# A change to a kernel

A Trainium2 kernel in raw Bass. Each change is traced through the code before it is run; then its result is given, and at the end why.

## The inputs

From the reference program:

~~~python
D_MODEL = 1024
BATCH = 1
SEQ = 512
DEPTH = 1
DEC_BATCH = 8
DEC_SEQ = 8
PAST_LEN = 1024
PAGE_SIZE = 128
POOL_WIDTH = D_MODEL // 2
POOL_WINDOWS = (2, 4, 8, 16)
POOL_GROUPS = len(POOL_WINDOWS)
POOL_GROUP_WIDTH = POOL_WIDTH // POOL_GROUPS
POOL_STATE = max(POOL_WINDOWS) - 1
HEAD_DIM = 64
N_HEADS = (D_MODEL - POOL_WIDTH) // HEAD_DIM
N_KV = 2
REP = N_HEADS // N_KV
NSA_WIDTH = N_HEADS * HEAD_DIM
KV_WIDTH = N_KV * HEAD_DIM
L_CMP = 32
STRIDE = 16
L_SEL = 64
TOP_N = 16
WINDOW = 512
N_BUCKETS = 32
MAX_DIST = 128
D_FF = ((8 * D_MODEL // 3 + 127) // 128) * 128
IN_WIDTH = POOL_WIDTH + NSA_WIDTH + 6 * KV_WIDTH + 3 * N_HEADS
ALPHA = (2.0 * DEPTH) ** 0.25
BETA = (8.0 * DEPTH) ** -0.25
Q_BLOCK = 64
LN_EPS = 1e-5
NEG = -1e30
kernel_name = "hymba_pool_nsa_macaron_decode_step"
~~~

The reference program's inputs, by name, type and shape:

~~~text
x_prompt: float32 [1, 512, 1024]
x_sample: float32 [8, 8, 1024]
c_prompt: float32 [1, 1024]
c_sample: float32 [8, 1024]
cache_k_cmp: float32 [1, 80, 128, 2, 64]
cache_v_cmp: float32 [1, 80, 128, 2, 64]
cache_k_slc: float32 [1, 80, 128, 2, 64]
cache_v_slc: float32 [1, 80, 128, 2, 64]
page_table: int32 [8, 8]
state_k_win: float32 [1, 8, 512, 2, 64]
state_v_win: float32 [1, 8, 512, 2, 64]
state_pool: float32 [1, 8, 15, 512]
w_ada: float32 [1, 1024, 9216]
b_ada: float32 [1, 9216]
ln_gain: float32 [1, 3, 1024]
ln_bias: float32 [1, 3, 1024]
w_ffn1_in: float32 [1, 1024, 5632]
w_ffn1_out: float32 [1, 2816, 1024]
w_ffn2_in: float32 [1, 1024, 5632]
w_ffn2_out: float32 [1, 2816, 1024]
w_in: float32 [1, 1024, 1816]
w_phi_k1: float32 [1, 2048, 64]
w_phi_k2: float32 [1, 64, 64]
w_phi_v1: float32 [1, 2048, 64]
w_phi_v2: float32 [1, 64, 64]
cmp_pos: float32 [1, 32, 64]
w_pool: float32 [1, 4, 128, 128]
pool_scale: float32 [1, 512]
w_out: float32 [1, 1024, 1024]
rel_bias: float32 [8, 32]
~~~

## The kernel

This version passes the check below. Parts that the changes do not touch are left out, as marked.

~~~python
from contextlib import ExitStack
import numpy as np
import concourse.bass as bass
from concourse import mybir
F32 = mybir.dt.float32
F32R = mybir.dt.float32r
I32 = mybir.dt.int32
ALU = mybir.AluOpType
ACT = mybir.ActivationFunctionType
AX = mybir.AxisListType
P = 128
D = 1024
KT = D // P
TP = 512
NB = 8
NI = 8
TS = NB * NI
# ... lines 18 to 23 stand in the diff
PAST, PAGE = 1024, 128
NPG = PAST // PAGE
WIN = 512
LC, STR = 32, 16
CP = (TP - LC) // STR + 1
# ... lines 29 to 33 left out
ALPHA = 2.0 ** 0.25
# ... lines 35 to 38 left out
QSC = -(DH ** -0.5)
EOFF = 128
BTW = EOFF + PAST + NI
# ... lines 42 to 50 stand in the diff
    CH0[_n], SL0[_n] = _c, tuple(_s)
    _c, _s = _c + _k, [_s[0] + _a, _s[1] + _b]
NCHUNK = _c
PV_BADA, PV_G, PV_B, PV_PS = 0, 72, 96, 120
PV_N = 124
SHIFT = (0, 24, 48)
SCALE = (8, 32, 56)
GATE = (16, 40, 64)
ACOL = 256
ADA_PRE, ADA_IN, ADA_OUT = 8, FT, 36 - 8 - FT
# ... lines 61 to 66 left out
def build(nc, x_prompt, x_sample, c_prompt, c_sample, cache_k_cmp, cache_v_cmp, cache_k_slc, cache_v_slc,
# ... lines 68 to 73 left out
    with ExitStack() as ctx:
        def sb(name, shape, dt=F32, where=ctx):
            return where.enter_context(nc.sbuf_tensor(name, shape, dt))
        def sem(name):
            return ctx.enter_context(nc.semaphore(name))
        XT = sb("XT", [P, KT, T])
        RAW = sb("RAW", [P, 2, WCH])
        WH = sb("WH", [P, 2, WCH], F32R)
        WL = sb("WL", [P, 2, WCH], F32R)
        AW = sb("AW", [P, 2, WCH])
        ADA = sb("ADA", [P, 72, NC])
        PV = sb("PV", [P, PV_N])
        CT = sb("CT", [P, KT, 32])
        SEL = sb("SEL", [P, NC])
        IDN = sb("IDN", [P, P])
        ONE = sb("ONE", [P, P])
        EPSC = sb("EPSC", [P, 1])
        IX = sb("IX", [1, NB * NPG], I32)
        T2 = sb("T2", [P, 2, T])
        RSUM = sb("RSUM", [P, P])
        COV = sb("COV", [P, NBLK])
        JV = sb("JV", [P, NBLK - 3])
# ... lines 96 to 101 stand in the diff
        HH = sb("HH", [P, FT, T], F32R, over)
        HL = sb("HL", [P, FT, T], F32R, over)
        over.close()
        AR2N, AR1N = 2 * KT * T, 2 * FT * T
        AR2 = sb("AR2", [P, AR2N])
        AR1 = sb("AR1", [P, AR1N])
# ... lines 108 to 120 left out
        ps = ctx.enter_context(nc.psum_tensor("ps", [P, 8, 512], F32))
# ... lines 122 to 126 left out
        chunk_mm = sem("chunk_mm")
        slot_free = [sem("slot_free0"), sem("slot_free1")]
# ... lines 129 to 143 left out
        ct_ready = sem("ct_ready")
        pv_t = sem("pv_t")
        x_t = sem("x_t")
# ... lines 147 to 159 stand in the diff
        us_ready = sem("us_ready")
# ... lines 161 to 170 stand in the diff
            return ap.rearrange("p (h t) -> p h t", h=2)
        def tile_at(tensor, m):
            return tensor[:, ds(m, 1), :].rearrange("p a (h t) -> p (a h) t", h=2)
        def load_chunk(sp, n, slot, parts):
            sp.wait_ge(split_done, n + 1)
            for dst, src in parts:
                sp.dma_start(dst, src).then_inc(raw_full[slot], 16)
# ... lines 178 to 191 left out
        def lo(dve, n, slot):
            dve.wait_ge(hi_done, n + 1)
            nc.vector.tensor_tensor(WL[:, slot, :], RAW[:, slot, :], WH[:, slot, :].bitcast(F32),
                                    ALU.subtract).then_inc(split_done, 1)
        def first_pair(pe, ph, made):
            pe.wait_ge(split_done, CH0[ph] + 1 + 3)
            for s in range(2):
                pe.wait_ge(slot_free[s], SL0[ph][s] + 1)
            for k in range(KT):
                pe.wait_ge(u_split, made + k + 1)
                for s in range(2):
                    w = (CH0[ph] + s) % 2
                    for q, (W, R) in enumerate(((WH, UH), (WH, UL), (WL, UH))):
                        for h in range(2):
                            mm = nc.tensor.matmul(ps[:, 2 * s + h, 0:HT], W[:, w, k * P:(k + 1) * P],
                                                  R[:, k, h * HT:(h + 1) * HT], start=(k == 0 and q == 0),
# ... lines 208 to 216 stand in the diff
                    for h in range(2):
                        mm = nc.tensor.matmul(ps[:, 2 * uslot + h, 0:HT], W[:, wslot, k * P:(k + 1) * P],
                                              R[:, k0 + k, h * HT:(h + 1) * HT],
                                              start=(first and k == 0 and q == 0),
                                              stop=(last and k == nk - 1 and q == 2))
            mm.then_inc(chunk_mm, 1)
        def next_chunk(ph, j):
            names = [q[0] for q in PHASES if q[1]]
            sizes = {q[0]: q[1] for q in PHASES}
            if j + 1 < sizes[ph]:
                return ph, j + 1
            i = names.index(ph) + 1
            return (names[i], 0) if i < len(names) else None
        def split_args(ph, j, it=None, per=0):
            n = CH0[ph] + j
            slot = n % 2
            k = (j - (slot - CH0[ph]) % 2) // 2
            full = landed(ph, slot, k)
            if it is not None:
                n = n + it * per
                full = full + it * (16 * DMAS[ph] * (per // 2))
            return n, slot, full
        AFTER = ("ffn1_in", "w_in", "ffn2_in")
        UCNT = (0, 1, 3)
        def mod_dve(m, i):
            buf = T2[:, m % 2, :]
# ... lines 243 to 252 left out
            nc.vector.tensor_tensor(us, us, sh, ALU.add).then_inc(u32_ready, 1)
        def mod_lo(dve, m, i):
            dve.wait_ge(uh_done, KT * UCNT[i] + m + 1)
            nc.vector.tensor_tensor(UL[:, m, :], T2[:, m % 2, :], UH[:, m, :].bitcast(F32),
                                    ALU.subtract).then_inc(u_split, 1)
# ... lines 258 to 329 stand in the diff
                xs = XT[:, m, TP:T].rearrange("p (b t) -> p b t", b=NB)
                us = T2[:, m % 2, TP:T].rearrange("p (b t) -> p b t", b=NB)
                sc = ADA[:, SCALE[mod] + m, 1:NC].unsqueeze(2).to_broadcast([P, NB, NI])
                sh = ADA[:, SHIFT[mod] + m, 1:NC].unsqueeze(2).to_broadcast([P, NB, NI])
# ... lines 334 to 342 stand in the diff
            buf = T2[:, 0, :]
            nc.vector.tensor_tensor(buf[:, 0:HT].unsqueeze(1), ps[:, 2 * s:2 * s + 1, 0:HT],
                                    g[:, :, 0:1].to_broadcast([P, 1, HT]), ALU.mult)
            nc.vector.tensor_tensor(buf[:, HT:TP].unsqueeze(1), ps[:, 2 * s + 1:2 * s + 2, 0:TP - HT],
                                    g[:, :, 0:1].to_broadcast([P, 1, TP - HT]), ALU.mult)
            nc.vector.tensor_tensor(buf[:, TP:T].rearrange("p (b t) -> p b t", b=NB),
                                    ps[:, 2 * s + 1, TP - HT:HT].rearrange("p (b t) -> p b t", b=NB),
                                    g[:, 0, 1:NC].unsqueeze(2).to_broadcast([P, NB, NI]),
                                    ALU.mult).then_inc(slot_free[s], 1)
            nc.vector.drain()
            nc.vector.scalar_tensor_tensor(out=XT[:, ds(m, 1), :], in0=XT[:, ds(m, 1), :], scalar=ALPHA,
                                           in1=buf.unsqueeze(1), op0=ALU.mult, op1=ALU.add)
            nc.vector.drain()
            nc.vector.tensor_tensor(RS[:, :].unsqueeze(1), RS[:, :].unsqueeze(1), XT[:, ds(m, 1), :], ALU.add)
        def ffn_pe(pe, i):
# ... lines 358 to 376 left out
            pe.wait_ge(hl_done, FT * i + 1)
            def out_body(it, ada):
                for s in range(2):
                    pe.wait_ge(slot_free[s], SL0[b][s] + 1 + it)
                    k0 = 0
                    n = it * 2 + (s + ADA_PRE + ADA_IN)
                    for c, nk in enumerate(OUTK):
                        j = 3 * s + c
                        product(pe, CH0[b] + it * 6 + j, (CH0[b] + j) % 2, s, k0, nk, HH, HL, c == 0, c == 2)
                        k0 += nk
                        if ada and c < 2:
# ... lines 388 to 398 stand in the diff
                in_act(act, i, a, 0, j, split_args(a, j + 1) if j else None)
            with act.Fori(1, FT // 2 - 1) as it:
                for j in range(4):
                    in_act(act, i, a, it, j, split_args(a, j + 1, it, 4))
# ... lines 403 to 407 left out
            with act.Fori(0, KT // 2 - 1) as it:
                for j in range(6):
                    hi(act, *split_args(b, j + 1, it, 6))
                    if i == 1 and j % 3 == 1:
                        ada_copy(act, it * 2 + (j // 3 + ADA_PRE + ADA_IN), j // 3, 1)
            for j in range(6):
# ... lines 414 to 419 stand in the diff
            if i == 1 and j == 2:
                ada_copy(act, it * 2 + ADA_PRE, 0, 1)
            f = it * 2 + j // 2
            if j % 2 == 0:
                act.wait_ge(chunk_mm, CH0[a] + it * 4 + (j + 3))
                nc.scalar.activation(tok2(MU[:, :]), psv(0), ACT.Silu).then_inc(slot_free[0], 1)
            else:
                act.wait_ge(slot_free[1], SL0[a][1] + 2 + it * 2 + j // 2)
                nc.scalar.activation(HH[:, ds(f, 1), :], T2[:, 0, :].unsqueeze(1), ACT.Copy).then_inc(hh_done, 1)
# ... lines 429 to 442 left out
        def ffn_dve(dve, i):
# ... lines 444 to 457 left out
            if i == 2:
                dve.wait_ge(ln_out, 2 * KT)
            def out_body(it, nxts):
                for s in range(2):
                    for c in range(3):
                        nx = nxts(3 * s + c)
                        if nx:
                            lo(dve, nx[0], nx[1])
                    residual(dve, it * 2 + s, s, 0 if i == 1 else 2, CH0[b] + it * 6 + (3 * s + 2 + 3))
# ... lines 467 to 478 stand in the diff
            w2v = w2[0].rearrange("(k p) n -> p k n", p=P)
            with sp.Fori(0, FT // 2) as it:
                for j in range(4):
                    slot = (CH0[a] + j) % 2
                    col = (it * 2 + j // 2) * P + (j % 2) * FF
# ... lines 484 to 487 left out
            def out_body(it, ada):
                for j in range(6):
                    slot = (CH0[b] + j) % 2
                    c = j % 3
                    k0, nk = sum(OUTK[:c]), OUTK[c]
                    load_chunk(sp, CH0[b] + it * 6 + j, slot,
                               [(RAW[:, slot, 0:nk * P].rearrange("p (k n) -> p k n", k=nk),
                                 w2v[:, k0:k0 + nk, ds((it * 2 + j // 3) * P, P)])])
                    if ada and j % 3 < 2:
                        ada_load(sp, it * 2 + (j // 3 + ADA_PRE + ADA_IN), j % 3)
# ... lines 498 to 507 left out
        def ada_part(pe, n, odd, half, pre=None):
            if half == 0:
                pe.wait_ge(ada_s, n + 1)
            if pre is None:
                pe.wait_ge(ada_full[half], (n - ADA_PRE) * 16 + 16)
                src = AW[:, half, :]
            else:
                pe.wait_ge(apre_full[n], 16)
                src = pre[:, half * 4 * ACOL:(half + 1) * 4 * ACOL]
# ... lines 517 to 553 left out
        def ada_evac_out(dve):
            dve.wait_ge(ada_sum, 2 + ADA_PRE + 1 + ADA_IN + ADA_OUT)
            ada_evac(2 * (ADA_PRE + ADA_IN), 5, 0, 2 * ADA_OUT)
            nc.vector.tensor_scalar(ADA[:, SCALE[2]:SCALE[2] + 8, :], ADA[:, SCALE[2]:SCALE[2] + 8, :], 1.0, None, ALU.add)
            nc.vector.tensor_scalar(ADA[:, GATE[2]:GATE[2] + 8, :], ADA[:, GATE[2]:GATE[2] + 8, :], 0.5, None, ALU.mult)
            nc.vector.drain()
            ada_fold(2)
# ... lines 561 to 565 left out
        QT = v1["QT"].rearrange("p (m t) -> p m t", m=15)
        NAT = v1["NAT"].rearrange("p (t n) -> p t n", t=5)
        NATP = v1["PX"][:, 0:1024].rearrange("p (t n) -> p t n", t=2)
        MKC, MVC, MKS, MVS, MKW, MVW, MG = 8, 9, 10, 11, 12, 13, 14
# ... lines 570 to 573 left out
        def win_parts(slot, c0, c1):
            wv = w_in[0].rearrange("(k p) n -> p k n", p=P)
            dst = RAW[:, slot, :].rearrange("p (k n) -> p k n", k=KT)
            return [(dst[:, :, 0:64], wv[:, :, c0]), (dst[:, :, 64:128], wv[:, :, c1])]
        NATG = []
# ... lines 579 to 583 left out
        def attn_sp(sp):
# ... lines 585 to 611 left out
            dst = RAW[:, slot, :].rearrange("p (k n) -> p k n", k=KT)
# ... lines 613 to 616 left out
            def out_load(q, j):
                slot = (n0 + j) % 2
                cols = ds((q + j) * P, P)
                dst = RAW[:, slot, :].rearrange("p (k n) -> p k n", k=KT)
# ... lines 621 to 666 left out
        def attn_pool(pool):
# ... lines 668 to 704 left out
            A_, B_ = PX[:, 0:528], PX[:, 528:1056]
            C_ = PX[:, 1056:1240].rearrange("p (b t) -> p b t", b=NB)
            D_ = PX[:, 1240:1424].rearrange("p (b t) -> p b t", b=NB)
# ... lines 708 to 713 left out
            for g, w in enumerate(POOLW):
# ... lines 715 to 718 left out
                cur, nxt, cs_, ns_ = A_, B_, C_, D_
# ... lines 720 to 766 left out
        def nat_pe(pe, k0, k1):
            for k in range(k0, k1):
                t, tiles, dst = NATG[k]
# ... lines 770 to 775 left out
        def nat_act(act, k0, k1):
            for k in range(k0, k1, 2):
                t, tiles, dst = NATG[k]
# ... lines 779 to 781 left out
        def nat_dve(dve, k0, k1):
            for k in range(k0 + 1, k1, 2):
                t, tiles, dst = NATG[k]
# ... lines 785 to 787 left out
        def attn_pe(pe):
# ... lines 789 to 909 left out
            def turn_keys(it):
                pe.wait_ge(ksn_full, it * 256 + 256)
                pe.wait_ge(kwn_full, it * 32 + 32)
                for k in range(6):
                    pe.wait_ge(sk_a, it * 6 + (k + 1))
                    for j in range(4):
                        src = KSN[:, k // 2, 4 * (k % 2) + j, :] if k < 4 else KWN[:, k - 4, j, :]
                        mm = nc.tensor.transpose(ps[:, 4 + k % 2, j * P:(j + 1) * P], src, IDN[:, :])
                    mm.then_inc(sk_t, 1)
            def pair_pe(it, last):
# ... lines 920 to 981 left out
                nc.tensor.transpose(ps[:, 6, 256:384], OW[:, :], IDN[:, :]).then_inc(so_t, 1)
            turn_keys(0)
            with pe.Fori(0, 3) as it:
# ... lines 985 to 995 stand in the diff
                act.wait_ge(chunk_mm, n + 3)
                dst = QT[:, ds(m, 1), :].rearrange("p a (h t) -> p (a h) t", h=2)
                nc.scalar.activation(dst, psv(s), ACT.Copy, scale=scale).then_inc(slot_free[s], 1)
# ... lines 999 to 1009 left out
            act.wait_ge(chunk_mm, CH0[a] + 14 + 3)
            nc.scalar.activation(tok2(QT[0:24, MG, :]), ps[0:24, 0:2, 0:HT], ACT.Sigmoid).then_inc(slot_free[0], 1)
# ... lines 1012 to 1045 left out
            with act.Fori(0, REP) as it:
                for i in range(16):
# ... lines 1048 to 1052 left out
                    if i % 2 == 1:
                        k = i - 1
                        nk = (item(k)[1] + 1) * P
# ... lines 1056 to 1061 left out
            for g in range(4):
                act.wait_ge(pm_mm, g + 1)
                b = 4 + 2 * (g % 2)
                nc.scalar.activation(tok2(QT[:, g, :]), ps[:, b:b + 2, 0:HT], ACT.Copy,
                                     scale=PV[:, PV_PS + g:PV_PS + g + 1]).then_inc(pm_done, 1)
            def keys(it):
                act.wait_ge(ss_mm, it + 1)
                for k in range(6):
                    act.wait_ge(sk_t, it * 6 + (k + 7))
                    dst = KTS[:, k // 2, 512 * (k % 2):512 * (k % 2) + 512] if k < 4 else KTW[:, k - 4, 0:512]
# ... lines 1072 to 1107 left out
            act.wait_ge(pm_done, 4)
            act.wait_ge(kv_out, 16 * KV_STORES)
            for m in range(KT):
# ... lines 1111 to 1116 stand in the diff
                n, slot, _f = split_args(*next_chunk(a, j))
                lo(dve, n, slot)
            dve.wait_ge(win_done, 15)
# ... lines 1120 to 1135 left out
            for t in range(4):
                n, m0 = 8 * t + 7, 384 - P * t + 31
# ... lines 1138 to 1167 left out
            with dve.Fori(0, REP) as it:
# ... lines 1169 to 1177 left out
                def evac(i):
                    nk = (item(i)[1] + 1) * P
# ... lines 1180 to 1211 left out
            with dve.Fori(0, 4) as it:
# ... lines 1213 to 1267 left out
                nc.vector.tensor_tensor(OW[:, 0:DH], OW[:, 0:DH], SO[:, 2], ALU.add).then_inc(ow_ready, 1)
                nc.vector.drain()
            for m in range(KT):
                dve.wait_ge(uh_done, KT * 2 + m + 1)
                nc.vector.tensor_tensor(UL[:, m, :], QT[:, m, :], UH[:, m, :].bitcast(F32), ALU.subtract).then_inc(u_split, 1)
            nc.vector.memset(RS[:, :], 0.0)
            nc.vector.drain()
            dve.wait_ge(ln_out, KT)
# ... lines 1276 to 1284 stand in the diff
        W2K, W2V, POSN, HG = (v2[k] for k in ("W2K", "W2V", "POSN", "HG"))
        WPHI = AW[:, :, :].rearrange("p v (l n) -> p v l n", l=LP)
        PG = AR1[:, 15 * T:15 * T + 2 * NB * PAST].rearrange("p (s j n) -> p s j n", s=2 * NB, j=NPG // 2)
        oPM = 15 * T + NB * PAST - 4 * LP * 32
        PM = AR1[:, oPM:oPM + 4 * LP * 32].rearrange("p (v g l n) -> p v g l n", v=2, g=NG, l=LP)
# ... lines 1290 to 1292 left out
        KSN = v3["KSN"].rearrange("p (b j n) -> p b j n", b=2, j=NPG)
        KWN = v3["KWN"].rearrange("p (b j n) -> p b j n", b=2, j=4)
        VWN = v3["VWN"].rearrange("p (b j n) -> p b j n", b=2, j=4)
        KTS = v3["KTS"].rearrange("p (b t) -> p b t", b=2)
        KTW = v3["KTW"].rearrange("p (b t) -> p b t", b=2)
# ... lines 1298 to 1326 left out
        BV = MU[:, 144:146]
# ... lines 1328 to 1340 left out
        pconv = sem("pconv")
        hg_ready = sem("hg_ready")
        cmp2 = sem("cmp2")
# ... lines 1344 to 1350 stand in the diff
        wpl_in = sem("wpl_in")
        pm_mm, pm_done = sem("pm_mm"), sem("pm_done")
        cs_mm, cx_ready, cp_ready, ct2_ready = sem("cs_mm"), sem("cx_ready"), sem("cp_ready"), sem("ct2_ready")
# ... lines 1354 to 1428 left out
        def prompt_blocks(eng, kv):
            for g in range(NG):
                for q in range(2):
                    src = QT[64 * g:64 * g + 64, MKC + kv, :]
                    src = bass.AP(src.tensor, src.offset + q, [list(src.ap[0]), [2, LP], [STR, CP]])
                    dst = PM[64 * q:64 * q + 64, kv, g, :, 0:CP]
# ... lines 1435 to 1443 left out
        def compress_evac(eng, kv, q):
            for b in range(NB):
# ... lines 1446 to 1448 left out
                for g in range(NG):
                    dst = KT8[64 * q:64 * q + 64, g, b]
                    src = ps[64 * g:64 * g + 64, 2 * (b % 2) + q, :].rearrange("p (j l) -> p l j", l=8)
# ... lines 1452 to 1463 left out
        def compress_gelu(act, kv):
# ... lines 1465 to 1471 left out
            nc.scalar.activation(HG[:, NB * CS:NB * CS + CP], ps[:, 6 + kv, 0:CP], ACT.Gelu_apprx_tanh,
                                 bias=BV[:, kv:kv + 1]).then_inc(hg_ready, 1)
        block = ctx.enter_context(nc.Block())
        @block.sync
        def _(sp):
            sp.dma_start(CN[0:1, :], c_prompt).then_inc(c_in, 16)
            sp.dma_start(CN[1:NC, :], c_sample).then_inc(c_in, 16)
            for at, src in ((PV_BADA, b_ada[0].rearrange("(t p) -> t p", p=P)),
# ... lines 1480 to 1482 left out
                sp.dma_start(PVN[at:at + src.shape[0], :], src).then_inc(vec_in, 16)
            for t in range(4):
                sp.dma_start(XN[:, t, :], x_prompt[0, t * P:(t + 1) * P, :]).then_inc(x_in, 16)
            sp.dma_start(XN[0:TS, 4, :], x_sample.rearrange("b t n -> (b t) n")).then_inc(x_in, 16)
            sp.dma_start(TAB[0:NH, :], rel_bias).then_inc(tab_in, 16)
            sp.dma_start(IX[:, :], page_table.rearrange("(a b) n -> a (b n)", a=1)).then_inc(ix_in, 16)
            for n in range(ADA_PRE):
                sp.dma_start(APRE[n].rearrange("p (k n) -> p k n", k=KT),
                             wav[:, :, n * ACOL:(n + 1) * ACOL]).then_inc(apre_full[n], 16)
# ... lines 1492 to 1503 stand in the diff
            nc.gpsimd.memset(IDN[:, :], 0.0)
            nc.gpsimd.memset(CT[:, :, :], 0.0)
            nc.gpsimd.memset(SEL[:, :], 0.0)
            nc.gpsimd.memset(ONE[:, :], 1.0)
# ... lines 1508 to 1539 left out
            for dst, top in ((BT, BTW - EOFF), (BW, WIN)):
                nc.gpsimd.tensor_copy(dst[0:NH, EOFF:EOFF + ex], TAB[0:NH, 0:ex])
                for b in range(ex, NBKT):
                    lo_, hi_ = runs[b], min(runs[b + 1], top)
                    last = nc.gpsimd.tensor_copy(dst[0:NH, EOFF + lo_:EOFF + hi_],
                                                 TAB[0:NH, b:b + 1].to_broadcast([NH, hi_ - lo_]))
            last.then_inc(bt_ready, 1)
# ... lines 1547 to 1549 left out
            for g in range(2):
                pool.sem_inc(added[g], 1)
# ... lines 1552 to 1557 stand in the diff
            act.sem_inc(ada_s, 2)
            act.sem_inc(sk_a, 2)
            act.sem_inc(so_a, 1)
            act.wait_ge(c_in, 32)
            nc.scalar.activation(CSL[0:NC, :], CN[0:NC, :], ACT.Silu).then_inc(c_silu, 1)
            act.wait_ge(c_t, 1)
            act.wait_ge(consts, 1)
            nc.scalar.activation(CT[:, :, 0:NC], ps[:, 6, 0:KT * NC].rearrange("p (k c) -> p k c", c=NC),
                                 ACT.Copy).then_inc(ct_ready, 1)
            for f in range(KT):
# ... lines 1568 to 1570 left out
                nc.scalar.activation(XT[:, f, TP:T], ps[:, 2 * s + 1, 0:TS], ACT.Copy).then_inc(slot_free[s], 1)
# ... lines 1572 to 1580 left out
            ln_act(act, 0, 1)
            attn_act(act)
# ... lines 1583 to 1592 stand in the diff
            pe.sem_inc(ada_mm, 2)
            pe.sem_inc(ada_sum, 2)
            pe.sem_inc(s_mm, 1)
            pe.sem_inc(t_done, 4)
            pe.sem_inc(av_done, 2)
            pe.sem_inc(sk_t, 6)
            pe.sem_inc(ss_mm, 1)
            pe.sem_inc(sav_done, 1)
# ... lines 1601 to 1606 left out
            nc.tensor.transpose(ps[:, 4, 0:PV_N], PVN[0:PV_N, :], IDN[0:PV_N, 0:PV_N]).then_inc(pv_t, 1)
# ... lines 1608 to 1628 left out
            ln_pe(pe, 2)
            for s in range(2):
# ... lines 1631 to 1650 stand in the diff
            dve.sem_inc(hl_done, 1)
            dve.sem_inc(kt_d, 2)
            dve.sem_inc(x_ready, 4)
            dve.sem_inc(comb[0], 1)
            dve.sem_inc(comb[1], 1)
            dve.sem_inc(sx_slc, 1)
            dve.sem_inc(so_comb, 1)
            dve.sem_inc(slot_free[0], 1)
            dve.sem_inc(slot_free[1], 1)
# ... lines 1660 to 1666 left out
            dve.wait_ge(slot_free[0], 5)
            dve.wait_ge(slot_free[1], 5)
# ... lines 1669 to 1676 left out
            ln_dve(dve, 0, 1)
            attn_dve(dve)
# ... lines 1679 to 1688 stand in the diff
        'cmp_pos', 'w_pool', 'pool_scale', 'w_out', 'rel_bias']
_KVP, _KVS, _KVW = (1, 1, TP, NG, DH), (1, NB, NI, NG, DH), (1, NB, WIN, NG, DH)
_OUTS = [((1, TP, D), 'float32'), ((NB, NI, D), 'float32')] + [(_KVP, 'float32')] * 6 + [((1, 1, PST, 512), 'float32')] \
# ... lines 1692 to 1709 left out
~~~

## The check

Each version is built for the chip and then run in the instruction-level simulator with its race detector on. The run must end, and the outputs must be finite and agree with the reference within bounds. A version can fail by a data race, a semaphore race, a deadlock, NaN or inf, wrong values, a read of memory that it has not written, or a refusal by the build. The simulator fills memory that was never written with NaN and refuses most reads of bytes that still belong to an earlier tile. The race detector takes semaphore waits and drains, with what follows from them, as order. Queue order serves between TensorE's matmuls and transposes, except in the row-tile case below; on another engine it does not order a compute instruction's write after an earlier compute instruction's read, whatever the distance. It also counts as data races, when nothing orders them, two engines on one PSUM bank and 32-partition quadrant, reads included; two matmuls from different row tiles of one tiling mode into one bank and quadrant; and two Pool instructions in which different Q7 cores both read or both write the same 16 partitions, the cores being counted from each operand's start partition. A wait on an engine's compute instruction covers its earlier compute instructions. Most reads of SBUF or PSUM bytes last written under another tensor's name are refused, padding included.

## Change 1, to the kernel above

~~~diff
--- before.py
+++ after.py
@@ -18,6 +18,7 @@
 T = TP + TS
 HT = T // 2
 NC = 1 + NB
+TT, NT = 96, T // 96
 FF = 2816
 FT = FF // P
 NH, NG, REP, DH = 8, 2, 4, 64
@@ -42,9 +43,9 @@
 BWW = EOFF + WIN + NI
 WCH = KT * P
 OUTK = (8, 7, 7)
-PHASES = [("setup", 0, 4, 4), ("ffn1_in", 2 * FT, FT, FT), ("ffn1_out", 3 * KT, 4, 4), ("ln0", 0, 1, 1),
-          ("w_in", 15, 8, 7), ("w_out", 8, 4, 4), ("ln1", 0, 1, 1), ("ffn2_in", 2 * FT, FT, FT),
-          ("ffn2_out", 3 * KT, 4, 4), ("ln2", 0, 1, 1), ("y", 0, 3, 2)]
+PHASES = [("setup", 0, 4, 4), ("ffn1_in", 2 * FT, FT, FT), ("ffn1_out", 3 * KT, 4, 4), ("ln0", 0, 1, 0),
+          ("w_in", 15, 8, 7), ("w_out", 8, 4, 4), ("ln1", 0, 1, 0), ("ffn2_in", 2 * FT, FT, FT),
+          ("ffn2_out", 3 * KT, 4, 4), ("ln2", 0, 1, 0), ("y", 0, 3, 2)]
 CH0, SL0 = {}, {}
 _c, _s = 0, [0, 0]
 for _n, _k, _a, _b in PHASES:
@@ -96,6 +97,7 @@
         RCN = sb("RCN", [P, PST])
         MU = sb("MU", [P, T])
         RS = sb("RS", [P, T])
+        STT = sb("STT", [TT, 9 * NT])
         over = ExitStack()
         UH = sb("UH", [P, KT, T], F32R, over)
         UL = sb("UL", [P, KT, T], F32R, over)
@@ -147,13 +149,15 @@
         ada_ready = sem("ada_ready")
         bt_ready = sem("bt_ready")
         bt_out = sem("bt_out")
-        sum_ready = sem("sum_ready")
-        stat_mm = sem("stat_mm")
+        stat_in, stat_mm = sem("stat_in"), sem("stat_mm")
+        PIVOT_SUM, PIVOT, Z_SUM, Z_LAST, MEAN, RSTD = (lambda i, q=q: 6 * i + q + 1 for q in range(6))
+        PIVOT_MM, PIVOT_BC, PART_MM, ZLAST_MM, SQLAST_MM, MEAN_BC, RSTD_BC = (lambda i, q=q: 7 * i + q + 1 for q in range(7))
+        dev_ready = sem("dev_ready")
+        sq_ready = sem("sq_ready")
+        sq_summed = sem("sq_summed")
+        var_ready, sd_ready = sem("var_ready"), sem("sd_ready")
+        mu_copied = sem("mu_copied")
         centered = sem("centered")
-        sq_ready = sem("sq_ready")
-        sq_added = sem("sq_added")
-        var_mm = sem("var_mm")
-        sd_ready = sem("sd_ready")
         normed = sem("normed")
         ln_out = sem("ln_out")
         u32_ready = sem("u32_ready")
@@ -161,10 +165,20 @@
         xn_read = sem("xn_read")
         uh_done = sem("uh_done")
         u_split = sem("u_split")
-        y_t = sem("y_t")
+        y_t = [sem("y_t0"), sem("y_t1")]
         y_a, y_d = sem("y_a"), sem("y_d")
         y_out = sem("y_out")
         YN = AR1[:, 0:5 * D].rearrange("p (t n) -> p t n", t=5)
+        def y_bank(t, half):
+            return ((0, 1, 2, 3, 2), (6, 7, 0, 1, 3))[half][t]
+        def y_evac(eng, t, half):
+            n = P if t < 4 else TS
+            eng.wait_ge(y_t[half], t + 1)
+            dst, src = YN[0:n, t, half * 512:half * 512 + 512], ps[0:n, y_bank(t, half), :]
+            if eng is nc.scalar:
+                nc.scalar.activation(dst, src, ACT.Copy).then_inc(y_a, 1)
+            else:
+                nc.vector.tensor_copy(dst, src).then_inc(y_d, 1)
         def psv(s):
             return ps[:, 2 * s:2 * s + 2, 0:HT]
         def tok2(ap):
@@ -208,9 +222,11 @@
                                                   stop=(k == KT - 1 and q == 2))
                     if k == KT - 1:
                         mm.then_inc(chunk_mm, 1)
-        def product(pe, n, wslot, uslot, k0, nk, RH, RL, first, last, made=None):
+        def product(pe, n, wslot, uslot, k0, nk, RH, RL, first, last, made=None, hook=None):
             pe.wait_ge(split_done, n + 3)
             for k in range(nk):
+                if hook is not None and k == 6:
+                    hook()
                 if made is not None:
                     pe.wait_ge(u_split, made + k + 1)
                 for q, (W, R) in enumerate(((WH, RH), (WH, RL), (WL, RH))):
@@ -258,72 +274,145 @@
         def mod_hi(act, m, i):
             act.wait_ge(u32_ready, KT * i + m + 1)
             nc.scalar.activation(UH[:, m, :], T2[:, m % 2, :], ACT.Copy).then_inc(uh_done, 1)
-        SQ = AR2[:, 0:KT * T].rearrange("p (m t) -> p m t", m=KT)
+        SQA = AR2[:, 0:KT * T].rearrange("p (m t) -> p m t", m=KT)
+        SQB = AR1[:, AR1N - KT * T:AR1N].rearrange("p (m t) -> p m t", m=KT)
+        SQS = (SQA, SQB, SQA)
+        PIV, ZA, QA, MUS, DEV, REST, VAR, SDV, RSV = (STT[:, q * NT:(q + 1) * NT] for q in range(9))
+        BMU, BRS = ps[:, 6:8, 0:HT], ps[:, 4:6, 0:HT]
+        OWN = 4
+        def token_sums(src, bank, col):
+            for j in range(NT):
+                mm = nc.tensor.matmul(ps[0:TT, bank, col + j:col + j + 1], src[:, j * TT:(j + 1) * TT], ONE[:, 0:1],
+                                      start=True, stop=True)
+            return mm
+        def token_spread(stat, bank):
+            for j in range(NT):
+                mm = nc.tensor.matmul(ps[:, bank + j // 3, (j % 3) * TT:(j % 3 + 1) * TT],
+                                      stat[:, j:j + 1].to_broadcast([TT, P]), IDN[0:TT, 0:TT], start=True, stop=True)
+            return mm
+        def pivot_sums(pe, i):
+            pe.wait_ge(stat_in, PIVOT_SUM(i))
+            token_sums(RS, 4, 0).then_inc(stat_mm, 1)
+        def pivot_spread(pe, i):
+            pe.wait_ge(stat_in, PIVOT(i))
+            token_spread(PIV, 6).then_inc(stat_mm, 1)
+        def part_sums(pe, i):
+            pe.wait_ge(stat_in, Z_SUM(i))
+            token_sums(RS, 4, 0)
         def ln_pe(pe, i):
-            s0, s1 = SL0[f"ln{i}"]
-            pe.wait_ge(sum_ready, i + 1)
-            pe.wait_ge(slot_free[0], s0 + 1)
-            for h in range(2):
-                mm = nc.tensor.matmul(ps[:, h, 0:HT], ONE[:, :], RS[:, h * HT:(h + 1) * HT], start=True, stop=True)
-            mm.then_inc(stat_mm, 1)
-            pe.wait_ge(slot_free[1], s1 + 1)
-            for m in range(0, KT, 2):
-                pe.wait_ge(sq_added, (KT * i + m) // 2 + 1)
-                for h in range(2):
-                    mm = nc.tensor.matmul(ps[:, 2 + h, 0:HT], ONE[:, :], SQ[:, m, h * HT:(h + 1) * HT],
-                                          start=(m == 0), stop=(m == KT - 2))
-            mm.then_inc(var_mm, 1)
-        def add_squares(dve, i, m):
-            dve.wait_ge(sq_ready, KT * i + m + 2)
-            nc.vector.tensor_tensor(SQ[:, m, :], SQ[:, m, :], SQ[:, m + 1, :], ALU.add).then_inc(sq_added, 1)
+            pe.wait_ge(sq_summed, i + 1)
+            token_sums(SQS[i][:, 0, :], 4, NT).then_inc(stat_mm, 1)
+            pe.wait_ge(stat_in, Z_LAST(i))
+            token_sums(XT[:, KT - 1, :], 5, 0).then_inc(stat_mm, 1)
+            pe.wait_ge(slot_free[0], SL0[f"ln{i}"][0] + 1)
+            pe.wait_ge(sq_ready, KT * (i + 1))
+            token_sums(SQS[i][:, KT - 1, :], 0, 0).then_inc(stat_mm, 1)
+            pe.wait_ge(stat_in, MEAN(i))
+            token_spread(MUS, 6).then_inc(stat_mm, 1)
+            pe.wait_ge(stat_in, RSTD(i))
+            token_spread(RSV, 4).then_inc(stat_mm, 1)
+        def pivot_dve(dve, i, tiles):
+            dve.wait_ge(stat_mm, PIVOT_MM(i))
+            nc.vector.tensor_scalar(PIV, ps[0:TT, 4, 0:NT], 1.0 / (tiles * P), None, ALU.mult).then_inc(stat_in, 1)
+        def deviations(dve, i, m0, m1):
+            dve.wait_ge(stat_mm, PIVOT_BC(i))
+            for m in range(m0, m1):
+                nc.vector.tensor_tensor(tok2(SQS[i][:, m, :]), tok2(XT[:, m, :]), BMU, ALU.subtract).then_inc(dev_ready, 1)
+        def squares(act, i, m0, m1):
+            for m in range(m0, m1):
+                act.wait_ge(dev_ready, KT * i + m + 1)
+                nc.scalar.activation(SQS[i][:, m, :], SQS[i][:, m, :], ACT.Square).then_inc(sq_ready, 1)
+        def residual_last(dve, i, gate, count):
+            dve.wait_ge(chunk_mm, count)
+            g, z, buf = ADA[:, GATE[gate] + KT - 1, :], XT[:, KT - 1, :], T2[:, 0, 0:TS]
+            nc.vector.tensor_tensor(buf.rearrange("p (b t) -> p b t", b=NB),
+                                    ps[:, 3, TP - HT:HT].rearrange("p (b t) -> p b t", b=NB),
+                                    g[:, 1:NC].unsqueeze(2).to_broadcast([P, NB, NI]), ALU.mult)
+            nc.vector.scalar_tensor_tensor(out=z[:, 0:HT], in0=ps[:, 2, 0:HT], scalar=g[:, 0:1], in1=z[:, 0:HT],
+                                           op0=ALU.mult, op1=ALU.add)
+            nc.vector.scalar_tensor_tensor(out=z[:, HT:TP], in0=ps[:, 3, 0:TP - HT], scalar=g[:, 0:1], in1=z[:, HT:TP],
+                                           op0=ALU.mult, op1=ALU.add).then_inc(slot_free[1], 1)
+            nc.vector.drain()
+            nc.vector.tensor_tensor(z[:, TP:T], z[:, TP:T], buf, ALU.add).then_inc(stat_in, 1)
+            nc.vector.drain()
+            deviations(dve, i, KT - 1, KT)
         def ln_dve(dve, i, mod):
-            dve.wait_ge(stat_mm, i + 1)
-            nc.vector.tensor_scalar(tok2(MU[:, :]), psv(0), 1.0 / D, None, ALU.mult).then_inc(slot_free[0], 1)
-            nc.vector.drain()
-            for m in range(KT):
-                nc.vector.tensor_tensor(XT[:, m, :], XT[:, m, :], MU[:, :], ALU.subtract).then_inc(centered, 1)
-                if m % 2 == 1 and m > 1:
-                    add_squares(dve, i, m - 3)
-            add_squares(dve, i, KT - 2)
+            dve.wait_ge(stat_mm, PART_MM(i))
+            nc.vector.tensor_scalar(STT[:, NT:3 * NT], ps[0:TT, 4, 0:2 * NT], 1.0 / D, None, ALU.mult)
+            nc.vector.drain()
+            dve.wait_ge(stat_mm, ZLAST_MM(i))
+            nc.vector.scalar_tensor_tensor(out=MUS, in0=ps[0:TT, 5, 0:NT], scalar=1.0 / D, in1=ZA,
+                                           op0=ALU.mult, op1=ALU.add).then_inc(stat_in, 1)
+            nc.vector.drain()
+            nc.vector.tensor_tensor(DEV, MUS, PIV, ALU.subtract)
+            nc.vector.drain()
+            nc.vector.tensor_tensor(REST, DEV, DEV, ALU.mult)
+            nc.vector.drain()
+            nc.vector.tensor_tensor(REST, QA, REST, ALU.subtract)
+            nc.vector.drain()
+            dve.wait_ge(stat_mm, SQLAST_MM(i))
+            nc.vector.scalar_tensor_tensor(out=VAR, in0=ps[0:TT, 0, 0:NT], scalar=1.0 / D, in1=REST,
+                                           op0=ALU.mult, op1=ALU.add).then_inc(var_ready, 1)
+            nc.vector.drain()
+            dve.sem_inc(slot_free[0], 1)
+            dve.wait_ge(sd_ready, i + 1)
+            nc.vector.reciprocal(RSV, SDV).then_inc(stat_in, 1)
             if mod is not None:
                 lo(dve, *split_args(AFTER[mod], 1)[:2])
-            for h in range(2):
-                dve.wait_ge(sd_ready, 2 * i + h + 1)
-                r = nc.vector.reciprocal(RS[:, h * HT:(h + 1) * HT], MU[:, h * HT:(h + 1) * HT])
-            r.then_inc(slot_free[1], 1)
+            def center(m):
+                if m < OWN:
+                    nc.vector.tensor_tensor(XT[:, m, :], XT[:, m, :], MU[:, :], ALU.subtract)
+            dve.wait_ge(mu_copied, i + 1)
+            center(0)
+            center(1)
+            dve.wait_ge(stat_mm, RSTD_BC(i))
             nc.vector.drain()
             for m in range(KT + 1):
                 if m < KT:
-                    nc.vector.tensor_tensor(XT[:, m, :], XT[:, m, :], RS[:, :], ALU.mult).then_inc(normed, 1)
+                    if 2 <= m < OWN:
+                        nc.vector.drain()
+                    if m >= OWN:
+                        dve.wait_ge(centered, (KT - OWN) * i + m - OWN + 1)
+                    nc.vector.tensor_tensor(tok2(XT[:, m, :]), tok2(XT[:, m, :]), BRS, ALU.mult).then_inc(normed, 1)
+                    if m + 2 < OWN:
+                        center(m + 2)
                 if mod is not None and m >= 1:
                     mod_lo(dve, m - 1, mod)
         def ln_act(act, i, mod):
-            for m in range(KT):
-                act.wait_ge(centered, KT * i + m + 1)
-                nc.scalar.activation(SQ[:, m, :], XT[:, m, :], ACT.Square).then_inc(sq_ready, 1)
+            squares(act, i, KT - 1, KT)
             if mod is not None:
                 hi(act, *split_args(AFTER[mod], 1))
-            act.wait_ge(var_mm, i + 1)
-            for h in range(2):
-                nc.scalar.activation(MU[:, h * HT:(h + 1) * HT], ps[:, 2 + h, 0:HT], ACT.Sqrt, bias=EPSC[:, :],
-                                     scale=1.0 / D).then_inc(sd_ready, 1)
+            act.wait_ge(var_ready, i + 1)
+            nc.scalar.activation(SDV, VAR, ACT.Sqrt, bias=EPSC[0:TT, :]).then_inc(sd_ready, 1)
+            act.wait_ge(stat_mm, MEAN_BC(i))
+            nc.scalar.activation(tok2(MU[:, :]), BMU, ACT.Copy).then_inc(mu_copied, 1)
             for m in range(KT):
                 act.wait_ge(normed, KT * i + m + 1)
                 if mod is None:
                     nc.scalar.activation(XT[:, m, :], XT[:, m, :], ACT.Identity,
                                          bias=PV[:, PV_B + 8 * i + m:PV_B + 8 * i + m + 1],
                                          scale=PV[:, PV_G + 8 * i + m:PV_G + 8 * i + m + 1]).then_inc(ln_out, 1)
+                    if m == KT // 2:
+                        y_evac(act, 0, 0)
+                        y_evac(act, 1, 0)
                     continue
                 if m >= 2:
                     act.wait_ge(u_split, KT * UCNT[mod] + m - 1)
-                for out in (T2[:, m % 2, 0:TP], UH[:, m, 0:TP]):
-                    a = nc.scalar.activation(out, XT[:, m, 0:TP], ACT.Identity, bias=ADA[:, SHIFT[mod] + m, 0:1],
-                                             scale=ADA[:, SCALE[mod] + m, 0:1])
-                a.then_inc(xn_read, 1)
-                act.wait_ge(us_ready, KT * i + m + 1)
-                nc.scalar.activation(UH[:, m, TP:T], T2[:, m % 2, TP:T], ACT.Copy).then_inc(uh_done, 1)
+                nc.scalar.activation(T2[:, m % 2, 0:TP], XT[:, m, 0:TP], ACT.Identity, bias=ADA[:, SHIFT[mod] + m, 0:1],
+                                     scale=ADA[:, SCALE[mod] + m, 0:1]).then_inc(xn_read, 1)
+                act.wait_ge(us_ready, KT * (mod - 1) + m + 1)
+                act.wait_ge(xn_read, KT * (mod - 1) + m + 1)
+                nc.scalar.activation(UH[:, m, :], T2[:, m % 2, :], ACT.Copy).then_inc(uh_done, 1)
         def ln_pool(pool, i, mod):
-            for m in range(KT):
+            sq = SQS[i]
+            for m in range(1, KT - 1):
+                pool.wait_ge(sq_ready, KT * i + m + 1)
+                pool.drain()
+                a = nc.gpsimd.tensor_tensor(sq[:, 0, :], sq[:, 0, :], sq[:, m, :], ALU.add)
+            a.then_inc(sq_summed, 1)
+            def center(m):
+                nc.gpsimd.tensor_tensor(XT[:, m, :], XT[:, m, :], MU[:, :], ALU.subtract).then_inc(centered, 1)
+            def modulated(m):
                 pool.wait_ge(normed, KT * i + m + 1)
                 if m >= 2:
                     pool.wait_ge(u_split, KT * UCNT[mod] + m - 1)
@@ -334,9 +423,18 @@
                 nc.gpsimd.tensor_tensor(us, xs, sc, ALU.mult)
                 pool.drain()
                 nc.gpsimd.tensor_tensor(us, us, sh, ALU.add).then_inc(us_ready, 1)
-                pool.wait_ge(xn_read, KT * i + m + 1)
-                nc.gpsimd.tensor_scalar(XT[:, m, :], XT[:, m, :], PV[:, PV_G + 8 * i + m:PV_G + 8 * i + m + 1],
-                                        PV[:, PV_B + 8 * i + m:PV_B + 8 * i + m + 1], ALU.mult, ALU.add).then_inc(ln_out, 1)
+            pool.wait_ge(mu_copied, i + 1)
+            center(OWN)
+            for m in range(KT):
+                if mod is not None:
+                    modulated(m)
+                if 1 <= m < KT - OWN:
+                    center(OWN + m)
+            if mod is not None:
+                for m in range(KT):
+                    pool.wait_ge(xn_read, KT * (mod - 1) + m + 1)
+                    nc.gpsimd.tensor_scalar(XT[:, m, :], XT[:, m, :], PV[:, PV_G + 8 * i + m:PV_G + 8 * i + m + 1],
+                                            PV[:, PV_B + 8 * i + m:PV_B + 8 * i + m + 1], ALU.mult, ALU.add).then_inc(ln_out, 1)
         def residual(dve, m, s, gate, count):
             dve.wait_ge(chunk_mm, count)
             g = ADA[:, ds(m + GATE[gate], 1), :]
@@ -388,11 +486,23 @@
                             ada_part(pe, n, s, c)
                     if ada:
                         ada_add(pe, n, s, 5, it * (4 * NC) + s * 2 * NC)
-            if i == 1:
-                with pe.Fori(0, ADA_OUT // 2) as it:
-                    out_body(it, True)
-            with pe.Fori(ADA_OUT // 2 if i == 1 else 0, KT // 2) as it:
-                out_body(it, False)
+            assert ADA_OUT // 2 == KT // 2 - 1
+            with pe.Fori(0, KT // 2 - 1) as it:
+                out_body(it, i == 1)
+            it = KT // 2 - 1
+            for s in range(2):
+                pe.wait_ge(slot_free[s], SL0[b][s] + 1 + it)
+                k0 = 0
+                for c, nk in enumerate(OUTK):
+                    j = 3 * s + c
+                    product(pe, CH0[b] + it * 6 + j, (CH0[b] + j) % 2, s, k0, nk, HH, HL, c == 0, c == 2)
+                    k0 += nk
+                    if j == 0:
+                        pivot_sums(pe, 2 * i - 2)
+                    elif j == 1:
+                        pivot_spread(pe, 2 * i - 2)
+                    elif j == 4:
+                        part_sums(pe, 2 * i - 2)
         def ffn_act(act, i):
             a, b = f"ffn{i}_in", f"ffn{i}_out"
             for j in range(4):
@@ -414,6 +524,10 @@
                 nxt = next_chunk(b, 6 * (KT // 2 - 1) + j)
                 if nxt:
                     hi(act, *split_args(*nxt))
+                if j == 2:
+                    squares(act, 2 * i - 2, 0, 4)
+                elif j == 3:
+                    squares(act, 2 * i - 2, 4, KT - 1)
         def in_act(act, i, a, it, j, nxt):
             if nxt:
                 hi(act, *nxt)
@@ -467,12 +581,27 @@
                 nc.vector.drain()
             with dve.Fori(0, KT // 2 - 1) as it:
                 out_body(it, lambda j: split_args(b, j + 1, it, 6))
-            out_body(KT // 2 - 1, lambda j: (lambda q: split_args(*q) if q else None)(
-                next_chunk(b, 6 * (KT // 2 - 1) + j)))
-            nc.vector.drain()
-            dve.sem_inc(sum_ready, 1)
-            if i == 1:
-                ada_evac_out(dve)
+            nc.vector.drain()
+            dve.sem_inc(stat_in, 1)
+            it, q = KT // 2 - 1, 2 * i - 2
+            for j in range(6):
+                nxt = next_chunk(b, 6 * it + j)
+                if nxt:
+                    lo(dve, *split_args(*nxt)[:2])
+                if j == 0:
+                    if i == 1:
+                        ada_evac_out(dve)
+                    pivot_dve(dve, q, KT - 2)
+                elif j == 2:
+                    deviations(dve, q, 0, 4)
+                    residual(dve, KT - 2, 0, 0 if i == 1 else 2, CH0[b] + it * 6 + (2 + 3))
+                    nc.vector.drain()
+                    dve.sem_inc(stat_in, 1)
+                elif j == 3:
+                    deviations(dve, q, 4, KT - 1)
+                    nc.vector.tensor_scalar(XT[:, KT - 1, :], XT[:, KT - 1, :], ALPHA, None, ALU.mult)
+                    nc.vector.drain()
+            residual_last(dve, q, 0 if i == 1 else 2, CH0[b] + it * 6 + (5 + 3))
         def ffn_sp(sp, i, w1, w2):
             a, b = f"ffn{i}_in", f"ffn{i}_out"
             w1v = w1[0].rearrange("(k p) n -> p k n", p=P)
@@ -985,11 +1114,14 @@
                 pair_pe(it, False)
             pair_pe(3, True)
             a = "w_out"
-            with pe.Fori(0, 4) as it:
-                for j in range(2):
-                    pe.wait_ge(slot_free[j], SL0[a][j] + 1 + it)
-                    product(pe, it * 2 + (CH0[a] + j), (CH0[a] + j) % 2, j, 0, KT, UH, UL, True, True,
-                            made=2 * KT if j == 0 else None)
+            for j in range(KT):
+                s = j % 2
+                pe.wait_ge(slot_free[s], SL0[a][s] + 1 + j // 2)
+                hook = {4: pivot_sums, 7: part_sums}.get(j)
+                product(pe, CH0[a] + j, (CH0[a] + j) % 2, s, 0, KT, UH, UL, True, True, made=2 * KT if j == 0 else None,
+                        hook=hook and (lambda: hook(pe, 1)))
+                if j == 4:
+                    pivot_spread(pe, 1)
         def attn_act(act):
             a = "w_in"
             def evac(m, s, scale, n):
@@ -1111,6 +1243,8 @@
                 nc.scalar.activation(UH[:, m, :], QT[:, m, :], ACT.Copy).then_inc(uh_done, 1)
             for j in range(8):
                 hi(act, *split_args(*next_chunk("w_out", j)))
+                if j >= 5:
+                    squares(act, 1, 3 * j - 15, min(3 * j - 12, KT - 1))
         def attn_dve(dve):
             a = "w_in"
             for j in range(1, 15):
@@ -1276,9 +1410,19 @@
             for j in range(8):
                 n, slot, _f = split_args(*next_chunk("w_out", j))
                 lo(dve, n, slot)
+                if j == 4:
+                    pivot_dve(dve, 1, 4)
+                elif j >= 5:
+                    deviations(dve, 1, 3 * j - 15, min(3 * j - 12, KT - 1))
+                if j == KT - 1:
+                    nc.vector.tensor_scalar(XT[:, j, :], XT[:, j, :], ALPHA, None, ALU.mult)
+                    nc.vector.drain()
+                    residual_last(dve, 1, 1, CH0["w_out"] + j + 3)
+                    continue
                 residual(dve, j, j % 2, 1, CH0["w_out"] + j + 3)
-            nc.vector.drain()
-            dve.sem_inc(sum_ready, 1)
+                if j in (3, KT - 2):
+                    nc.vector.drain()
+                    dve.sem_inc(stat_in, 1)
         v2 = carve(AR2, AR2N, [("KT8", NB * PAST), ("W2K", P), ("W2V", P), ("POSN", P), ("HG", 536)])
         LP = LC // 2
         KT8 = v2["KT8"].rearrange("p (g b l j) -> p g b l j", g=NG, b=NB, l=8)
@@ -1344,7 +1488,6 @@
         kc_ready, vc_ready = sem("kc_ready"), sem("vc_ready")
         gs_in, sb_in = sem("gs_in"), sem("sb_in")
         rev_done = sem("rev_done")
-        cb_ready = sem("cb_ready")
         gn_t, gn_ready = sem("gn_t"), sem("gn_ready")
         spn_in, spn_t, exs_ready = sem("spn_in"), sem("spn_t"), sem("exs_ready")
         pooled = sem("pooled")
@@ -1492,12 +1635,13 @@
             ffn_sp(sp, 1, w_ffn1_in, w_ffn1_out)
             attn_sp(sp)
             ffn_sp(sp, 2, w_ffn2_in, w_ffn2_out)
-            for t in range(5):
-                sp.wait_ge(y_a, t + 1)
-                sp.wait_ge(y_d, t + 1)
+            for t, half, done, count in ((0, 0, y_a, 1), (1, 0, y_a, 2), (2, 0, y_d, 1), (3, 0, y_d, 2), (4, 0, y_d, 3),
+                                         (0, 1, y_a, 3), (1, 1, y_d, 4), (2, 1, y_a, 4), (3, 1, y_d, 5), (4, 1, y_a, 5)):
+                sp.wait_ge(done, count)
                 dst = y_p[0, t * P:(t + 1) * P, :] if t < 4 else y_s.rearrange("b t n -> (b t) n")
-                sp.dma_start(dst, YN[0:P if t < 4 else TS, t, :]).then_inc(y_out, 16)
-            sp.wait_ge(y_out, 5 * 16)
+                sp.dma_start(dst[:, half * 512:half * 512 + 512],
+                             YN[0:P if t < 4 else TS, t, half * 512:half * 512 + 512]).then_inc(y_out, 16)
+            sp.wait_ge(y_out, 10 * 16)
             final_waits(sp)
         @block.gpsimd
         def _(pool):
@@ -1552,6 +1696,7 @@
             ln_pool(pool, 0, 1)
             attn_pool(pool)
             ln_pool(pool, 1, 2)
+            ln_pool(pool, 2, None)
         @block.scalar
         def _(act):
             act.sem_inc(kt_a, 2)
@@ -1583,10 +1728,8 @@
             ln_act(act, 1, 2)
             ffn_act(act, 2)
             ln_act(act, 2, None)
-            for t in range(5):
-                n = P if t < 4 else TS
-                act.wait_ge(y_t, t + 1)
-                nc.scalar.activation(YN[0:n, t, 0:512], ps[0:n, 2 * t % 8, :], ACT.Copy).then_inc(y_a, 1)
+            for t in (0, 2, 4):
+                y_evac(act, t, 1)
         @block.tensor
         def _(pe):
             pe.sem_inc(chunk_mm, 2)
@@ -1631,20 +1774,24 @@
                 pe.wait_ge(slot_free[s], SL0["y"][s] + 1)
             def y_tile(t, m):
                 n = P if t < 4 else TS
-                return nc.tensor.transpose(ps[0:n, 2 * t % 8 + m // 4, (m % 4) * P:(m % 4 + 1) * P],
+                return nc.tensor.transpose(ps[0:n, y_bank(t, m // 4), (m % 4) * P:(m % 4 + 1) * P],
                                            XT[:, m, t * P:t * P + n], IDN[:, :])
-            for m in range(KT - 1):
+            for m in range(KT):
                 pe.wait_ge(ln_out, 2 * KT + m + 1)
                 for t in range(4):
-                    y_tile(t, m)
-            pe.wait_ge(ln_out, 3 * KT)
-            for t in range(4):
-                y_tile(t, KT - 1).then_inc(y_t, 1)
-            pe.wait_ge(y_a, 1)
+                    if m == 4 and t >= 2:
+                        pe.wait_ge(y_a, t - 1)
+                    mm = y_tile(t, m)
+                    if m % 4 == 3:
+                        mm.then_inc(y_t[m // 4], 1)
             pe.wait_ge(y_d, 1)
-            for m in range(KT):
-                mm = y_tile(4, m)
-            mm.then_inc(y_t, 1)
+            for k in range(4):
+                mm = y_tile(4, k)
+            mm.then_inc(y_t[0], 1)
+            pe.wait_ge(y_d, 2)
+            for k in range(4, KT):
+                mm = y_tile(4, k)
+            mm.then_inc(y_t[1], 1)
         @block.vector
         def _(dve):
             dve.sem_inc(split_done, 2)
@@ -1679,10 +1826,8 @@
             ln_dve(dve, 1, 2)
             ffn_dve(dve, 2)
             ln_dve(dve, 2, None)
-            for t in range(5):
-                n = P if t < 4 else TS
-                dve.wait_ge(y_t, t + 1)
-                nc.vector.tensor_copy(YN[0:n, t, 512:D], ps[0:n, 2 * t % 8 + 1, :]).then_inc(y_d, 1)
+            for t, half in ((2, 0), (3, 0), (4, 0), (1, 1), (3, 1)):
+                y_evac(dve, t, half)
 _INS = ['x_prompt', 'x_sample', 'c_prompt', 'c_sample', 'cache_k_cmp', 'cache_v_cmp', 'cache_k_slc', 'cache_v_slc',
         'page_table', 'state_k_win', 'state_v_win', 'state_pool', 'w_ada', 'b_ada', 'ln_gain', 'ln_bias',
         'w_ffn1_in', 'w_ffn1_out', 'w_ffn2_in', 'w_ffn2_out', 'w_in', 'w_phi_k1', 'w_phi_k2', 'w_phi_v1', 'w_phi_v2',
~~~

### Trace

1. Diff in order.
 - Constants TT=96, NT=576//96=6. The ln phases now use one slot-0 unit and no slot-1 unit.
 - New STT [96,54].
 - Semaphores stat_in (6 per norm), stat_mm (7 per norm), dev_ready, sq_summed, var_ready, mu_copied and two y_t. y_bank and y_evac are new.
 - `product` gains a hook.
 - LayerNorm is rewritten: SQA in AR2, SQB in AR1's tail, banks 4 to 7 and bank 0, centering split between DVE and Pool.
 - ffn_out's last trip is unrolled on PE, and ACT and DVE hooks are added. w_out is unrolled.
 - Output y moves by half rows. cb_ready is dropped. Pool gets `ln_pool(pool, 2, None)`.

2. Shapes. `token_sums` takes src[:, 96 columns] as stationary and ONE[:,0:1] as moving, giving [96,1] in one PSUM column. Six calls cover 576 tokens. Each has start=True, which clears bits and not data, so earlier columns survive, as the Trainium skill's PSUM page states. `token_spread` has K=96 and gives out[p,t]=stat[t,j]. Bank + j//3, column (j%3)*96 fills 288 = HT per bank, matching BMU and BRS. Every new DVE tensor operation has at most one PSUM input, and Pool touches only SBUF.

3. Arithmetic. The pivot is RS/(6·128) in the ffn case, where RS holds tiles 0 to 5, and RS/(4·128) in w_out after j=3. `STT[:, NT:3*NT]` is ZA and QA, filled from bank 4 columns 0..11: part_sums wrote 0..5 and the square sums 6..11. VAR = QA − (mu−piv)² + last/D, which is the variance. Tile 7 is multiplied by ALPHA before residual_last, and RS excludes it while `token_sums(XT[:, KT - 1, :], 5, 0)` adds it. The values hold.

4. Counts. DVE raises stat_in six times: sum, pivot, Z_SUM, Z_LAST, MEAN, RSTD. All come from one engine, and the bare sem_incs follow drains. PE raises stat_mm as pivot sums, spread, parts, last, last squares, mean, rstd: 1..7. For i=1 these become 7..12 and 8..14. centered rises by 4 per norm and DVE waits 4i+m−3, so m=4 needs 1 and m=7 needs 4. xn_read and us_ready use KT*(mod−1), that is 0 and 8, which equals KT*i.

5. Can the ffn_out last trip deadlock?
 - PE runs product 0, then pivot_sums, whose count DVE raised before its j loop.
 - DVE j=0 does lo(1), then waits PIVOT_MM, which needs nothing from product 1.
 - PE runs product 1, then spread; the PIVOT count is there.
 - DVE j=2 does lo(3), deviations 0..3 and residual 6 on product 2, then Z_SUM.
 - Product 3 needs only lo(3). Product 4 needs lo(4), issued at DVE j=3.
 - part_sums after product 4 needs Z_SUM, from j=2.
 - ACT does hi(j+1) before its squares, so DVE's lo never waits behind them.
 No cycle.

6. The same in w_out. The hook at k=6 of product 4 needs residual 3. DVE j=4 does lo(5), then pivot_dve. Deviations are 0..2 at j=5, 3..5 at j=6 and tile 6 at j=7, each after its residual. The hook in product 7 needs residual 6, while lo(7) came earlier at j=6. Trips match on ACT. Hook matmuls write bank 4, and the open groups are in banks 0 to 3.

7. Bank sharing. Is bank 4 rewritten under a DVE read? Part sums wait Z_SUM, after pivot_dve; RSTD follows all reads of 4 and 5. Banks 6 and 7: MUS spread waits MEAN, issued after deviations(7) on DVE, and ACT's copy waits MEAN_BC. Bank 0: PE waits slot_free[0] at SL0+1, and DVE releases it after a drain. Bank 5 holds the ada sums in ffn1, but ada_evac_out reads them at j=0 and Z_LAST comes later. The ada adds all precede the last PE trip since ADA_OUT//2 = 3 = KT//2−1. The ada helper bodies are left out.

8. SQA over UH. UH is dead in ffn_out, and ACT rewrites UH only after MEAN_BC. PE reached that after sq_summed and its reads of squares 0 and 7, so Pool's reads are covered too. SQB is AR1 20736..25343, needed because UH/UL are live in w_out. DVE writes it after PIVOT_BC, behind PE's attention reads and, through uh_done, behind ACT's kv_out wait. Other attention readers of that tail are in left-out lines, so no fault can be shown. All SQ reads use the AR name that wrote them.

9. XT handling. DVE center(0) and center(1) follow drains after deviations, then a drain precedes the multiply. For m=2 and m=3 a drain stands in front. Pool centers 4..7 after mu_copied, whose chain includes PE's XT[7] read and DVE's deviations. Pool's affine waits xn_read, and its own xs reads are followed by `pool.drain()`. Could Pool stall DVE? center(6) follows modulated(2), needing normed 2 and one u_split, both produced before DVE waits for tile 6. center(7) follows modulated(3), needing u_split of tile 1, issued in DVE trip m=2.

10. T2 and MU. ACT waits both xn_read and us_ready before copying T2 to UH, and T2[m%2] is reused after u_split m−1, the split of tile m−2. ffn_in's MU write follows chunk_mm, u_split of tile 7, normed, and centered. RS is read by PE until PART_MM, which DVE waits for before any memset.

11. Slots. ln contributes (1,0). slot_free[1]'s last count in the ffn and w_out phases comes from residual_last's second scalar_tensor_tensor, the last read of banks 2 and 3. The y and first_pair thresholds agree.

12. Tail. Half 0 goes to banks 0,1,2,3, and half 1 to 6,7,0,1. At m=4, t=2 and t=3 wait y_a 1 and 2, the evacuations of banks 0 and 1. ACT makes them after ln_out of tile 4, and they need only the m=3 transposes. Tile 4 uses banks 2 and 3 after y_d 1 and 2. y_a order (0,0),(1,0),(0,1),(2,1),(4,1) and y_d order (2,0),(3,0),(4,0),(1,1),(3,1) match SP's counts, and ten stores match 160. BRS in 4,5 is untouched. `eng is nc.scalar` relies on the builder passing that object, which the printed lines do not show.

13. STT adds 216 bytes per partition. The sum of printed tensors is near 200 KiB of about 208, with lines 108 to 120 left out. AR and U/H tensors keep equal sizes, so aliasing is unchanged.

14. Weighing. The riskiest new access is SQB written over AR1's tail in w_out, closed for PE by `dve.wait_ge(stat_mm, PIVOT_BC(i))`, with left-out readers as residual doubt. No printed line yields a fault; a pass is the forecast.

Verdict before the run: it passes the check (chance of passing: 77 in 100).

### Result

The version passed the check. It also gave the right result on a Trainium2 chip.

## Why change 1 passed

A near version failed with a data race:

~~~text
RaceCondition: Single-core race (core 0)
READ(XT) without proper synchronization with prior op WRITE(XT) which is DVE instruction #222, but this READ is only synchronized with DVE instructions through #221.
Prior Instruction I-8802 : DVE TensorTensor out=[dt.float32@XT_set+1152:[[4608, 128], [1, 576]]] in=[dt.float32@XT_set+1152:[[4608, 128], [1, 576]], dt.float32@MU_set:[[576, 128], [1, 576]]] op=AluOpType.subtract 
Current Instruction I-8807 : DVE TensorTensor out=[dt.float32@XT_set+1152:[[4608, 128], [1, 576]]] in=[dt.float32@XT_set+1152:[[4608, 128], [1, 576]], dt.float32@ps_set+2048:[[4096, 128], [512, 2], [1, 288]]] op=AluOpType.mult  update:S[normed]++1
~~~

From that version to this one:

~~~diff
--- before.py
+++ after.py
@@ -370,4 +370,6 @@
             for m in range(KT + 1):
                 if m < KT:
+                    if 2 <= m < OWN:
+                        nc.vector.drain()
                     if m >= OWN:
                         dve.wait_ge(centered, (KT - OWN) * i + m - OWN + 1)
~~~

The delicate place is the vector engine's pipelined centering in `ln_dve`. `center(0)` and `center(1)` run first, and a drain separates them from the first multiply. After that, trip m issues `center(m + 2)`: trip 0 subtracts MU from tile 2 and trip 1 from tile 3. Trips 2 and 3 multiply the same tiles in place. The new `if 2 <= m < OWN: nc.vector.drain()` stands between each subtract and its multiply.

The near version lacks only those two lines, and its message names the pair. I-8802 subtracts `MU` into `XT_set+1152`, which is 2·576, tile 2. I-8807 multiplies that tile by `ps_set+2048`, bank 4, the start of `BRS`. The read is ordered only through DVE #221, while the subtract is #222. Likely #221 is the trip-0 multiply: the `uh_done` wait in `mod_lo` leads back through `normed` to that multiply, which was issued before `center(2)`.

The deciding rule is in the check's text, which takes waits and drains as order, and in the message. The Trainium skill's VectorE page likewise says the automatic pipeline flush does not make a same-engine read-after-write safe. Tiles 4 to 7 are centered by Pool and ordered by `centered`. The passing version also gave the right result on the chip; the near version on a chip: not run.

The trace in hindsight. The forecast was right. Step 9 decided it: "For m=2 and m=3 a drain stands in front." Two steps contain false words. Step 5: "DVE's lo never waits behind them". ACT issues squares 0 to 3 at j=2, before hi(4) at j=3, so lo(4) does wait behind them; no cycle follows, because DVE issues deviations 0 to 3 at its own j=2. Step 9: "needing normed 2". For i=0, `modulated(2)` waits for normed 3. Step 14 ranked SQB over AR1's tail as riskiest and left its readers open; the pass shows no checker fault there. Steps 7, 8 and 13 leaned on left-out lines, and step 12 left `eng is nc.scalar` open; the result settles that build question and the space doubt.

To carry over. When a loop on the vector engine is software-pipelined so that one trip writes a tile in place and a later trip reads it, check for a drain or a wait that covers that exact write; a wait whose chain ends at the instruction just before it does not.
